# A change to a kernel

A Trainium2 kernel in raw Bass. Each change is traced through the code before it is run; then its result is given, and at the end why.

## The inputs

From the reference program:

~~~python
D_MODEL = 1024
BATCH = 1
SEQ = 256
DEPTH = 2
N_MIXERS = 2
N_GLA_LAYERS = (DEPTH + 1) // 2
N_SB_LAYERS = DEPTH // 2
D_FF = 2816
EPS = 1e-6
GLA_HEADS = 4
GLA_DK = D_MODEL // 2
GLA_DV = D_MODEL
GLA_HK = GLA_DK // GLA_HEADS
GLA_HV = GLA_DV // GLA_HEADS
GLA_GATE_RANK = 16
GLA_GATE_TAU = 16.0
GLA_CHUNK = 64
GLA_IN_COLS = GLA_DK + GLA_DK + GLA_DV + GLA_DV + GLA_GATE_RANK
SB_HEADS = 16
SB_HD = D_MODEL // SB_HEADS
SB_QBLOCK = 128
SB_IN_COLS = 3 * D_MODEL
DEPTH_2 = 1
N_META = 16
NORM_EPS = 1e-6
SSM_WIDTH = D_MODEL // 2
SSM_GROUP = 16
SSM_GROUPS = SSM_WIDTH // SSM_GROUP
SSM_STATE = 64
ML_WIDTH = D_MODEL
ML_HEADS = 4
ML_HEAD_DIM = ML_WIDTH // ML_HEADS
ML_CHUNK = 64
ML_CONV = 4
ML_QKV_BLOCK = 4
PEER_HEADS = 8
PEER_NKEYS = 128
PEER_EXPERTS = PEER_NKEYS * PEER_NKEYS
PEER_TOPK = 16
PEER_QDIM = 256
PEER_HALF = PEER_QDIM // 2
PEER_TOKEN_BLOCK = 256
IN_COLS = SSM_WIDTH + 2 * ML_WIDTH + 2 * D_MODEL
_drawn_inputs = setup_inputs
def setup_inputs(seed=0):
    out = dict(first_inputs(seed))
    for name, value in second_inputs(seed + 1).items():
        if name != "x":
            out[name + "_2"] = value
    return out
def setup_inputs(seed=0):
    import zlib
    import numpy as np
    out = dict(_drawn_inputs(seed))
    spreads = {}
    factors = {'ffn2_norm': 3.636,
     'gla_o_norm': 3.187,
     'ssm_a_re_2': 64.0,
     'ssm_a_im_2': 40.656,
     'ssm_log_dt_2': 42.64,
     'ssm_b_re_2': 51.456,
     'ssm_b_im_2': 51.44,
     'ssm_c_re_2': 53.32,
     'ssm_c_im_2': 53.64,
     'ssm_w_glu_2': 10.582,
     'ssm_b_glu_2': 178.587,
     'ml_conv_b_2': 3.092,
     'ml_norm_g_2': 4.697,
     'norm2_g_2': 5.113,
     'final_norm_g_2': 21.953,
     'ml_skip_2': 3.249}
    for name, (base, spread) in spreads.items():
        noise = np.random.default_rng([zlib.crc32(name.encode()), seed]).standard_normal(out[name].shape)
        drawn = base * np.exp(spread * noise) if base else spread * noise
        out[name] = __import__('jax').numpy.asarray(drawn.astype(out[name].dtype))
    for name, factor in factors.items():
        out[name] = (out[name] * factor).astype(out[name].dtype)
    return out
~~~

## The kernel

This version passes the check below. Parts that the changes do not touch are left out, as marked.

~~~python
from contextlib import ExitStack
import numpy as np
import concourse.bass as bass
from concourse import mybir
F32 = mybir.dt.float32
BF16 = mybir.dt.bfloat16
F32R = mybir.dt.float32r
U32 = mybir.dt.uint32
ACT = mybir.ActivationFunctionType
ALU = mybir.AluOpType
AX_X = mybir.AxisListType.X
P = 128
D = 1024
DC = D // P
SEQ = 256
META = 16
TOK = SEQ + META
# ... lines 18 to 32 left out
POOL_CONV_FROM = 12
S5_TURN = 6.283185
ML_H, ML_D = 4, 256
PE_H, PE_K, PE_N = 8, 16, 128
# ... lines 37 to 48 stand in the diff
WARM = 20
ROUND = 12582912.0
RAW = 6
SPLIT = 4
BODY = 12
def packet_plan():
    at, n = {}, 0
    for name, count in (
        ("ffn0", 3 * FT), ("gla_in", 24), ("gla_out", 8), ("ffn1", 3 * FT),
        ("ffn2", 3 * FT), ("sb_in", 24), ("sb_out", 8), ("ffn3", 3 * FT),
        ("w_in", 36), ("s5_glu", 2), ("s5_out", 4), ("ml_out", 8), ("w_out", 8),
        ("peer_q", 16),
# ... lines 61 to 64 left out
AT, PACKETS = packet_plan()
# ... lines 66 to 77 left out
GAIN = {n: i for i, n in enumerate(
# ... lines 79 to 105 left out
    return ap.unsqueeze(2).to_broadcast([ap.shape[0], ap.shape[1], n])
def bcast(ap, n):
    return ap.unsqueeze(1).to_broadcast([ap.shape[0], n, ap.shape[1]])
def raw_slot(k, n):
# ... lines 110 to 115 stand in the diff
    pe.matmul(out, w_hi, x_hi, start=start, stop=False, **kw)
    pe.matmul(out, w_hi, x_lo, start=False, stop=False, **kw)
    return pe.matmul(out, w_lo, x_hi, start=False, stop=stop, **kw)
def mm_packet(k, pe, n, out, t0=0, T=SEQ, kc=DC, col=0, chunks=None, arrives=None, leaves=None):
    hi, lo = (p.rearrange("p (c m) -> p c m", c=kc) for p in parts_of(k, n))
    for c in range(kc):
        if chunks is not None:
            pe.wait_ge(k.xl_ready, chunks + c + 1)
        if arrives is not None:
            pe.wait_ge(arrives[0], arrives[1] + c + 1)
        last = matmul3(pe, out, hi[:, c, col:col + 128], lo[:, c, col:col + 128],
                       k.xs[:, 0, c, t0:t0 + T], k.xs[:, 1, c, t0:t0 + T], c == 0, c == kc - 1)
        if leaves is not None and c < kc - 1:
            last.then_inc(leaves, 1)
    return last
# ... lines 131 to 137 stand in the diff
    else:
        act.wait_ge(k.tile_done, i * BODY + (n + 1))
        act.wait_ge(k.landed[m % RAW], i * (16 * BODY // RAW) + 16 * (m // RAW + 1))
    act.activation(parts_of(k, m)[0], raw_slot(k, m), ACT.Copy).then_inc(k.hi_done, 1)
def split(k, dve, c, src, t0=0, T=SEQ):
    k.dve(dve.tensor_copy(k.xs[:, 0, c, t0:t0 + T], src))
    k.dve.settle(dve)
    return dve.tensor_tensor(k.xs[:, 1, c, t0:t0 + T], src, k.xs[:, 0, c, t0:t0 + T].bitcast(F32), ALU.subtract)
def keep_warm(k, pe, count, bank=4, lo=0):
    for _ in range(count):
        pe.matmul(k.ps[:, bank, lo:512], k.zero_bf[:, 0:P], k.zero_bf[:, lo:512], start=True, stop=True)
# ... lines 149 to 154 left out
def gain_col(k, gain, c):
    return k.small["gains"][:, gain * DC + c:gain * DC + c + 1]
def norm_act(k, act, r, e, x, gain, between=lambda: None, late_first=True):
    if k.x_mode != "projected":
        for c in range(DC):
# ... lines 160 to 162 left out
            act.activation(k.xs[:, 0, c, 0:SEQ], src, ACT.Copy, scale=gain_col(k, gain, c)).then_inc(k.xh_ready, 1)
# ... lines 164 to 168 left out
    for i in range(4):
        if k.x_mode == "fed" and i % 2 == 0:
            act.wait_ge(k.xl_ready, DC * e + 2 * i + 4)
# ... lines 172 to 180 left out
    act.activation(k.rms[:, 0:SEQ], k.ps[:, 7, 0:SEQ], ACT.Sqrt, bias=k.eps, scale=1.0 / D).then_inc(k.rms_ready, 1)
# ... lines 182 to 185 left out
def copy_x(k, act, x):
    for h in range(2):
        act.activation(x[:, 4 * h:4 * h + 4, :], k.x_half(h), ACT.Copy).then_inc(k.x_copied, 1)
def mm_pair(k, pe, n0, outs, e, t0=0, T=SEQ):
    if k.x_mode == "projected":
        pe.wait_ge(k.xl_ready, DC * e + 2)
    for i, out in enumerate(outs):
        wait_packet(k, pe, n0 + i)
        hi, lo = (p.rearrange("p (c m) -> p c m", c=DC) for p in parts_of(k, n0 + i))
# ... lines 195 to 199 left out
    for i, out in enumerate(outs):
        hi = parts_of(k, n0 + i)[0].rearrange("p (c m) -> p c m", c=DC)
        for c in range(DC):
            if i == 0:
                pe.wait_ge(k.xl_ready, DC * e + c + 1)
            last = pe.matmul(out, hi[:, c, :], k.xs[:, 1, c, t0:t0 + T], start=False, stop=(c == DC - 1))
        last.then_inc(k.tile_done, 1)
def sum_bank(k, bank):
    return k.ps[:, bank, :].rearrange("p (a t) -> p a t", a=2)
def sum_squares(k, dve, r, bank=7, sq=None, t0=0):
    total = sum_bank(k, bank)
    sq = k.sq if sq is None else sq
    for i in range(1, 4):
# ... lines 213 to 217 left out
        else:
            dve.tensor_tensor(sq[:, 0:2, t0:t0 + SEQ], total, part, ALU.add).then_inc(k.sq_sum, 1)
# ... lines 220 to 222 left out
        last = pe.matmul(k.ps[:, 7, 0:SEQ], k.ones, k.sq[:, c, 0:SEQ], start=(c == 0), stop=(c == 1))
    last.then_inc(k.ss_ready, 1)
def norm_low(k, dve, e, x, gain):
    if k.x_mode == "projected":
        return
    for c in range(DC):
# ... lines 229 to 231 left out
        dve.scalar_tensor_tensor(out=k.xs[:, 1, c, 0:SEQ], in0=src, scalar=gain_col(k, gain, c),
                                 in1=k.xs[:, 0, c, 0:SEQ].bitcast(F32), op0=ALU.mult, op1=ALU.subtract
                                 ).then_inc(k.xl_ready, 1)
# ... lines 235 to 240 left out
        last = pe.matmul(k.ps[:, 6, t:t + 1], k.rstd[0:1, t * P:(t + 1) * P], k.ones[0:1, 0:1], start=True, stop=True)
# ... lines 242 to 252 left out
def columns_act(k, act, q):
    act.wait_ge(k.col_ss, q + 1)
    act.activation(k.rcol, k.ps[:, 5:7, 0], ACT.Sqrt, bias=k.eps, scale=1.0 / D).then_inc(k.col_rms, 1)
def columns_dve(k, dve, q, ready=None):
# ... lines 257 to 260 left out
    else:
        dve.reciprocal(k.rcol, k.rcol).then_inc(ready, 1)
        dve.wait_ge(ready, 1)
class Tiles:
    def __init__(self, k, engs):
        self.k, self.engs, self.base = k, engs, (k.dve_tiles, k.act_tiles)
        k.dve_tiles += engs.count("D")
# ... lines 268 to 271 left out
    def wait_emptied(self, pe, n):
        if self.engs[n] == "D":
            pe.wait_ge(self.k.dve_emptied, self.base[0] + self.engs[:n + 1].count("D"))
        else:
            pe.wait_ge(self.k.act_emptied, self.base[1] + self.engs[:n + 1].count("A"))
# ... lines 277 to 319 left out
    for engine in (block.scalar, block.vector, block.tensor):
# ... lines 321 to 328 left out
def weights_in(k, block, wstream):
    @block.sync
    def _(sp):
        for dst, src in k.first_loads:
            sp.dma_start(dst, src).then_inc(k.x_in, 16)
        for n in range(RAW):
# ... lines 335 to 349 stand in the diff
        def one(n, i=None):
            pool.wait_ge(k.hi_done, n + 1 if i is None else i * BODY + (n + 1))
            hi, lo = parts_of(k, n)
            pool.tensor_tensor(lo, raw_slot(k, n), hi.bitcast(F32), ALU.subtract).then_inc(k.lo_done, 1)
        turns = (last - first) // BODY
        if turns > 1:
            with pool.Fori(0, turns) as i:
                for j in range(BODY):
                    one(first + j, i)
        for n in range(first + BODY * turns if turns > 1 else first, last):
            one(n)
def s5_functions(k, act, part):
# ... lines 362 to 364 left out
    else:
# ... lines 366 to 369 left out
        act.activation(k.s5_half, k.s5_theta, ACT.Sin, scale=0.5).then_inc(k.s5_act, 1)
def s5_steps(k, dve):
# ... lines 372 to 427 left out
    def folded(p, c):
        def step():
            dve.scalar_tensor_tensor(out=es[:, c, :], in0=ec[:, c, :], scalar=ROUND, in1=es[:, c, :],
                                     op0=ALU.subtract, op1=ALU.subtract).then_inc(k.s5_turns, 1)
# ... lines 432 to 438 left out
def s5_table(k, act, p):
# ... lines 440 to 444 left out
    act.activation(es, es, ACT.Sin, scale=-S5_TURN)
    act.activation(ec, ec, ACT.Sin, bias=k.quarter, scale=-S5_TURN).then_inc(k.s5_made, 1)
def feed_forward(k, block, q, gain, packet, at_end=lambda dve: None):
# ... lines 448 to 458 left out
    def _(act):
        def first_parts():
            if packet == 0:
                for n in range(SPLIT):
                    act.wait_ge(k.landed[n], 16)
                    act.activation(parts_of(k, n)[0], raw_slot(k, n), ACT.Copy).then_inc(k.hi_done, 1)
        norm_act(k, act, r, e, x, gain, between=first_parts)
# ... lines 466 to 483 left out
    def _(dve):
# ... lines 485 to 487 left out
        def one(b, f, n_gate, n_up, first=False):
            dve.wait_ge(k.tile_done, n_gate)
# ... lines 490 to 492 left out
            dve.wait_ge(k.tile_done, n_up)
# ... lines 494 to 501 left out
            dve.tensor_tensor(hl, h, hh.bitcast(F32), ALU.subtract).then_inc(k.h_ready, 1)
# ... lines 503 to 511 left out
        for b in range(4):
            if b < 3:
                dve.wait_ge(k.y_done, 3 * q + b + 1)
            else:
                dve.wait_ge(k.tile_done, packet + 3 * FT)
            yb = y[:, b, :].rearrange("p (a t) -> p a t", a=2)
            dve.scalar_tensor_tensor(out=yb, in0=yb, scalar=0.5, in1=x[:, 2 * b:2 * b + 2, :],
                                     op0=ALU.mult, op1=ALU.add).then_inc(k.x_added, 1)
    @block.tensor
    def _(pe):
        def half(w, b, n, wait):
            pe.wait_ge(k.lo_done, wait)
            hi, lo = (p.rearrange("p (c m) -> p c m", c=DC) for p in parts_of(k, n))
# ... lines 525 to 527 left out
            last.then_inc(k.tile_done, 1)
        def down(b, n, wait, f, stop=False):
            pe.wait_ge(k.h_ready, f)
            pe.wait_ge(k.lo_done, wait)
            hi, lo = parts_of(k, n)
# ... lines 533 to 538 left out
            last.then_inc(k.tile_done, 1)
# ... lines 540 to 546 left out
        half(1, 1, packet + 3, packet + 4)
        down(0, packet + 4, packet + 5, base + 1)
        with pe.Fori(0, (FT - 2) // 4) as i:
            for j in range(4):
                n = packet + 5 + 3 * j
# ... lines 552 to 555 left out
        n = packet + 3 * FT - 1
        down((FT - 1) % 2, n, n + 1, base + FT, stop=True)
    k.x_mode, k.late = "fed", packet + 3 * FT - 1
    k.x_made = [(k.x_added, 4 * q + c // 2 + 1) for c in range(DC)]
# ... lines 560 to 566 stand in the diff
    k.copies += DC
    tile = lambda n: k.ps[:, bank[n], 0:SEQ]
    late = 5
    @block.tensor
    def _(pe):
        for n in range(8):
            if n == 0:
                pe.wait_ge(ready, count - DC + 1 if by_chunk else count)
            wait_packet(k, pe, packet + n)
            arrives = (ready, count - DC) if n == 0 and by_chunk else None
            mm_packet(k, pe, packet + n, tile(n), arrives=arrives, leaves=k.xs_free if n == 7 else None
                      ).then_inc(k.tile_done, 1)
    @block.scalar
    def _(act):
        def copy(n):
            act.wait_ge(k.dve_emptied, base + n + 1)
            if n >= 6:
                act.wait_ge(k.xl_ready, DC * e + n + 1)
            act.activation(k.x[:, n, META:TOK], tile(n), ACT.Copy).then_inc(k.x_copied, 1)
        def high(c):
# ... lines 587 to 592 stand in the diff
            copy(n)
            for step in beside[n:n + 1]:
                step(act)
        for c in range(6):
            high(c)
        refill(k, act, packet + 6)
# ... lines 599 to 603 left out
    def _(dve):
        def add(n):
            dve.wait_ge(k.tile_done, packet + n + 1)
            dve.tensor_tensor(tile(n), tile(n), k.x[:, n, META:TOK], ALU.add).then_inc(k.dve_emptied, 1)
        def rest(c):
            dve.wait_ge(k.xh_ready, DC * e + c + 1)
            dve.scalar_tensor_tensor(out=k.xs[:, 1, c, 0:SEQ], in0=tile(c), scalar=gain_col(k, gain, c),
                                     in1=k.xs[:, 0, c, 0:SEQ].bitcast(F32), op0=ALU.mult, op1=ALU.subtract
# ... lines 612 to 617 stand in the diff
        for c in range(late, DC):
            rest(c)
    k.x_mode, k.late = "projected", packet + 7
def wide_packets(k, pe, n0, banks, free):
    for j in range(4):
# ... lines 623 to 625 left out
        hi, lo = (p.rearrange("p (c m) -> p c m", c=2) for p in parts_of(k, n0 + j))
        for t in range(2):
            for i in range(2):
                c = 2 * j + i
                last = matmul3(pe, k.ps[:, banks[t], :], k.xs[:, 0, c, t * P:(t + 1) * P],
                               k.xs[:, 1, c, t * P:(t + 1) * P], hi[:, i, :], lo[:, i, :], c == 0, c == DC - 1)
        last.then_inc(k.tile_done, 1)
def gated_linear_attention(k, block, gain):
    x = k.x[:, :, META:TOK]
    sm, ps = k.small, k.ps
    r, e0, cq = k.norms, k.early, k.turns
# ... lines 637 to 659 left out
    tiles = Tiles(k, ["D"] * 20)
    p0 = AT["gla_in"]
    bank = [4, 5, 2, 3] + [n % 4 for n in range(4, 8)]
    k.copies += 2
    copies = k.copies
    for engine in (block.scalar, block.vector, block.tensor):
        engine(lambda e: e.wait_ge(k.small_in, 16 * len(k.small_loads)))
    @block.scalar
    def _(act):
# ... lines 669 to 673 left out
        k.act(act.activation(az, az, ACT.Exp, scale=-1.0))
# ... lines 675 to 691 left out
        def root(i):
# ... lines 693 to 697 left out
            act.activation(q, q, ACT.Exp, scale=-0.5).then_inc(k.gla_rms, 1)
# ... lines 699 to 705 left out
        def high(h):
            act.wait_ge(k.gla_normed, h + 1)
            act.wait_ge(k.tile_done, p0 + 24)
# ... lines 709 to 718 left out
    def _(dve):
# ... lines 720 to 738 left out
        for n in range(4):
            dve.wait_ge(k.tile_done, p0 + n + 1)
# ... lines 741 to 753 left out
        for n in range(4, 8):
            dve.wait_ge(k.tile_done, p0 + n + 1)
            dve.tensor_tensor(ks[:, n - 4, :], ps[:, bank[n], 0:SEQ], rstd, ALU.mult).then_inc(k.dve_emptied, 1)
        turned_dve(k, dve, cq)
        for half in range(2):
            dve.wait_ge(k.tile_done, p0 + 8 + 4 * (half + 1))
# ... lines 760 to 763 left out
        def empty(n):
            dve.wait_ge(k.tile_done, p0 + 17 + n)
# ... lines 766 to 798 left out
        def rest(h):
            dve.wait_ge(k.gla_high, h + 1)
            hi, lo = (k.xs[:, i, 2 * h:2 * h + 2, 0:SEQ] for i in range(2))
            dve.tensor_tensor(lo, o[:, h, :].rearrange("p (e t) -> p e t", e=2), hi.bitcast(F32), ALU.subtract
                              ).then_inc(k.mix_ready, 2)
# ... lines 804 to 814 left out
        dve.wait_ge(k.tile_done, p0 + 24)
# ... lines 816 to 825 left out
    def _(pe):
        def tile(n):
            f = n if n < 8 else n - 4
            tiles.wait_free(pe, f)
            wait_packet(k, pe, p0 + n)
            mm_packet(k, pe, p0 + n, ps[:, f % 4, 0:SEQ]).then_inc(k.tile_done, 1)
# ... lines 832 to 853 left out
        def scores(h):
            b = ps[:, 4 + h % 2, :]
            pe.wait_ge(k.gla_qk, 5 * (h + 1))
            if h >= 2:
                pe.wait_ge(k.gla_st, h - 1)
            q = lambda i: eq[:, h, C * i:C * (i + 1)]
            kk = lambda i, lo, n: ek[:, h, off[i] + lo:off[i] + lo + n]
            pe.matmul(b[0:C, 0:C], kk(0, 0, C), q(0), start=True, stop=True)
            pe.matmul(b[:, C:2 * C], kk(1, 0, P), q(1), start=True, stop=True)
            pe.matmul(b[:, 2 * C:3 * C], kk(2, 0, P), q(2), start=True, stop=True)
            pe.matmul(b[:, 3 * C:4 * C], kk(3, 0, P), q(3), start=True, stop=True)
            pe.matmul(b[0:C, 4 * C:5 * C], kk(2, P, C), q(2), start=True, stop=True)
            pe.matmul(b[:, 5 * C:6 * C], kk(3, P, P), q(3), start=True, stop=True).then_inc(k.gla_s, 1)
# ... lines 867 to 900 left out
def stick_breaking(k, block, gain):
    x = k.x[:, :, META:TOK]
    ps = k.ps
    r, e0, cq = k.norms, k.early, k.turns
# ... lines 905 to 912 left out
    tiles = Tiles(k, ["D"] * 20)
    p0 = AT["sb_in"]
# ... lines 915 to 920 left out
    bank = lambda h: (4, 5, 0, 1)[h % 4]
    @block.scalar
    def _(act):
        norm_act(k, act, r, e0, x, gain, between=lambda: s5_functions(k, act, 0))
# ... lines 925 to 934 left out
        def weights(g):
# ... lines 936 to 938 left out
            act.activation(w[:, g % 2, :], ps[:, bank(g), 0:N3], ACT.Exp).then_inc(k.sb_exp, 1)
# ... lines 940 to 955 left out
    def _(dve):
# ... lines 957 to 959 left out
        def beside(most):
# ... lines 961 to 971 left out
        for n in range(16):
            dve.wait_ge(k.tile_done, p0 + n + 1)
# ... lines 974 to 996 left out
        for half in range(2):
            dve.wait_ge(k.tile_done, p0 + 16 + 4 * (half + 1))
# ... lines 999 to 1007 left out
        dve.tensor_tensor(k.both_gains, gains[:, GAIN["final"] * DC:(GAIN["final"] + 1) * DC],
                          gains[:, GAIN["norm1"] * DC:(GAIN["norm1"] + 1) * DC], ALU.mult).then_inc(k.gains_made, 1)
        for h in range(2, SB_H + 2):
# ... lines 1011 to 1017 left out
            if h >= 2 and (h - 2) % 2 == 1:
                g = h - 2
                dve.wait_ge(k.sb_av, g + 1)
                split(k, dve, g // 2, ps[:, 6 + (g // 2) % 2, 0:SEQ]).then_inc(k.mix_ready, 1)
    @block.tensor
    def _(pe):
# ... lines 1024 to 1026 left out
        for n in range(2, 16):
            tiles.wait_free(pe, n)
            wait_packet(k, pe, p0 + n)
            mm_packet(k, pe, p0 + n, ps[:, tile_bank[n], 0:SEQ]).then_inc(k.tile_done, 1)
# ... lines 1031 to 1143 left out
def input_and_states(k, block, final, gain):
    ps, sm = k.ps, k.small
    r, e0 = k.norms, k.early
# ... lines 1147 to 1160 left out
    p0 = AT["w_in"]
    tiles = k.in_tiles = Tiles(k, ["D"] * 36)
    cw = sm["conv_w"].rearrange("p (c m) -> p c m", c=DC)
    bank = [5, 4, 0, 2] + [(1, 0, 2)[n % 3] for n in range(32)]
# ... lines 1165 to 1169 left out
    def _(act):
        between_act(k, act, r, e0, final)
        for n in range(36):
# ... lines 1173 to 1176 left out
            if 0 <= c < DC:
# ... lines 1178 to 1180 left out
                act.activation(k.xc[:, c, :], k.xm[:, c, 0:TOK], ACT.Identity, bias=sm["conv_b"][:, c:c + 1],
                               scale=cw[:, c, 0:1])
# ... lines 1183 to 1269 left out
        def tile(n):
            if n >= 5:
                tiles.wait_emptied(pe, n - 3)
            wait_packet(k, pe, p0 + n)
            t0, T = (0, TOK) if n < 12 else (META, SEQ)
            mm_packet(k, pe, p0 + n, ps[:, bank[n], 0:T], t0, T).then_inc(k.tile_done, 1)
# ... lines 1276 to 1309 left out
def convolve(k, block, first, last):
    @block.gpsimd
    def _(pool):
        def low(n):
            pool.wait_ge(k.hi_done, n + 1)
            hi, lo = parts_of(k, n)
            pool.tensor_tensor(lo, raw_slot(k, n), hi.bitcast(F32), ALU.subtract).then_inc(k.lo_done, 1)
# ... lines 1317 to 1350 left out
def mlstm(k, block):
    ps, sm = k.ps, k.small
# ... lines 1353 to 1386 left out
    def _(act):
        act.wait_ge(k.s5_h, S5_C)
        for c in range(DC):
            act.wait_ge(k.ml_qkv, 2 * c + 1)
            act.activation(q_all[:, c, :], ps[:, (2 * c) % 5, 0:TOK], ACT.Copy).then_inc(k.act_emptied, 1)
        act.preload_act_table(ACT.Sigmoid)
        for j in range(4):
            act.wait_ge(k.tile_done, pg + j // 2 + 1)
# ... lines 1395 to 1411 left out
        def decays(h):
# ... lines 1413 to 1416 left out
            for i, (lo, n) in enumerate(spans):
                act.activation(part(dm[:, b], i, n), ps[0:n, b, asks[i] - META:SEQ], ACT.Exp, bias=ccol[0:n, i, h:h + 1],
                               scale=-1.0)
            act.activation(em[:, b, :], ps[:, b, SEQ:2 * SEQ], ACT.Exp, scale=-1.0).then_inc(k.ml_exp, 1)
        def inverse(h):
# ... lines 1422 to 1425 left out
            act.activation(d, d, ACT.Exp, scale=-1.0).then_inc(k.ml_inv, 1)
        def root(h):
# ... lines 1428 to 1431 left out
            act.activation(q, q, ACT.Exp, scale=-0.5).then_inc(k.ml_rms, 1)
# ... lines 1433 to 1450 left out
    def _(dve):
# ... lines 1452 to 1459 left out
        def gated(j):
# ... lines 1461 to 1463 left out
            split(k, dve, j, yg[:, j, :]).then_inc(k.s5_yg, 1)
        def s5_out(n):
            dve.wait_ge(k.tile_done, po + n // 2 + 1)
# ... lines 1467 to 1475 left out
        dve.wait_ge(k.tile_done, AT["w_in"] + 36)
        for j in range(4):
            dve.wait_ge(k.s5_gelu, j + 1)
            split(k, dve, j, y[:, j, :]).then_inc(k.s5_ys, 1)
# ... lines 1480 to 1483 left out
        dve.wait_ge(k.tile_done, pg + 2)
# ... lines 1485 to 1499 left out
        dve.tensor_tensor(bb[R, :], gf[R, :], mx[R, :], ALU.add).then_inc(k.ml_dve, 1)
# ... lines 1501 to 1506 left out
        for s, (lo, n) in enumerate(spans):
# ... lines 1508 to 1544 left out
        def normed(h):
# ... lines 1546 to 1563 left out
            for e in range(2):
                c = 2 * h + e
                dve.tensor_tensor(k.xs[:, 1, c, 0:SEQ], k.sig[:, c, :], k.xs[:, 0, c, 0:SEQ].bitcast(F32), ALU.subtract
                                  ).then_inc(k.mix_ready, 1)
# ... lines 1568 to 1582 left out
    def _(pe):
# ... lines 1584 to 1600 left out
        for n in range(2):
# ... lines 1602 to 1607 left out
            last.then_inc(k.tile_done, 1)
# ... lines 1609 to 1630 left out
        def s5_out(n):
# ... lines 1632 to 1639 left out
            last.then_inc(k.tile_done, 1)
        s5_out(0)
        for s, (lo, n) in enumerate(spans):
# ... lines 1643 to 1650 left out
        for s, (lo, n) in enumerate(spans):
# ... lines 1652 to 1661 left out
        def scores(h):
            q = lambda e, lo, hi: q_all[:, 2 * h + e, lo:hi]
            kk = lambda e, i: k_all[:, 2 * h + e, spans[i][0]:spans[i][0] + spans[i][1]]
            if h >= 2:
                pe.wait_ge(k.ml_sT, h - 1)
            for i, (lo, n) in enumerate(spans):
                for e in range(2):
                    last = pe.matmul(part(ps[:, 2 + h % 2], i, n), kk(e, i), q(e, asks[i], TOK), start=(e == 0), stop=(e == 1),
                                     skip_group_check=True)
            last.then_inc(k.ml_s, 1)
# ... lines 1672 to 1714 left out
def mix_out(k, block, ins):
    packet = AT["ml_out"]
    ps = k.ps
# ... lines 1718 to 1722 left out
    def _(pe):
        for n in range(8):
            wait_packet(k, pe, packet + n)
            mm_packet(k, pe, packet + n, ps[:, n, 0:SEQ], arrives=None if n else (k.mix_ready, sums - DC),
                      leaves=k.xs_free if n == 7 else None).then_inc(k.tile_done, 1)
    @block.scalar
    def _(act):
        act.dma_start(k.peer_gain, bcast_rows(ins["rows"], 0)).then_inc(k.rows_in, 16)
        act.dma_start(k.peer_keys, ins["keys"]).then_inc(k.keys_in, 16)
        def high(c):
# ... lines 1733 to 1735 left out
            act.activation(k.xs[:, 0, c, 0:SEQ], ps[:, c, 0:SEQ], ACT.Copy).then_inc(k.mix_high, 1)
# ... lines 1737 to 1744 left out
    def _(dve):
        def total(n):
            dve.wait_ge(k.tile_done, packet + n + 1)
# ... lines 1748 to 1750 left out
            dve.tensor_tensor(b, b, k.sig[:, 8 + n, :], ALU.add).then_inc(k.mix_sum, 1)
        def rest(c):
            dve.wait_ge(k.mix_high, c + 1)
            dve.tensor_tensor(k.xs[:, 1, c, 0:SEQ], ps[:, c, 0:SEQ], k.xs[:, 0, c, 0:SEQ].bitcast(F32), ALU.subtract
                              ).then_inc(k.mix_ready, 1)
        dve.wait_ge(k.sig_made, 3)
        for n in range(7):
            total(n)
        for c in range(late):
            rest(c)
# ... lines 1761 to 1767 stand in the diff
    r, e0, cq = k.norms, k.early, k.columns
    k.norms += 1
    k.early += 1
# ... lines 1771 to 1775 left out
    p0 = AT["peer_q"]
# ... lines 1777 to 1802 left out
    @block.scalar
    def _(act):
        norm_act(k, act, None, e0, x, gain, late_first=False)
# ... lines 1806 to 1825 stand in the diff
            act.wait_ge(k.pr_g, g + 1)
            act.activation(gate[:, g % 2, :], gate[:, g % 2, :], ACT.Exp, accum_out=total[:, g % 2:g % 2 + 1]
                           ).then_inc(k.pr_e, 1)
        def slot(n):
# ... lines 1830 to 1835 left out
            k.act(act.activation(w[:, b, s:s + 1], acts[:, b, s:s + 1], ACT.Copy, scale=gate[:, b, s:s + 1]))
# ... lines 1837 to 1839 left out
            act.activation(diag[:, n % 4, :], k.ident, ACT.Copy, scale=w[:, b, s:s + 1]).then_inc(k.px_diag, 1)
            if s == PE_EXP_AT and g + 1 < GROUPS:
                exponentials(g + 1)
        def finish(t):
# ... lines 1844 to 1849 left out
            act.activation(rms[:, t:t + 1], rms[:, t:t + 1], ACT.Sqrt, bias=k.eps, scale=1.0 / D).then_inc(k.px_rms, 1)
        def store(t):
            halves = ((0, 512), (512, D)) if t else ((0, D),)
            for i, (lo, hi) in enumerate(halves):
                act.wait_ge(k.px_out, 2 * t + (i + 1 if t else 2))
                act.dma_start(out[t * P:(t + 1) * P, lo:hi], res[:, t, lo:hi]).then_inc(k.stored, 16)
        for n in range(PE_TILES_FIRST):
            tile(n)
            if n % 2 and n > 1:
                scores(n // 2)
            if n == 5:
                exponentials(0)
        for n in range(SLOTS):
            g, s = n // PE_K, n % PE_K
            if n - PE_EVICT_LAG in PE_TILE_AT:
                tile(PE_TILE_AT[n - PE_EVICT_LAG])
            m = PE_TILE_AT.get(n - PE_SCORES_LAG - 1, 0)
# ... lines 1867 to 1873 stand in the diff
                finish(0)
            if g == PE_H and s == 7:
                store(0)
        act.preload_act_table(ACT.Sqrt)
        finish(1)
        store(1)
        act.wait_ge(k.stored, 48)
    @block.tensor
# ... lines 1882 to 1889 stand in the diff
                pe.wait_ge(k.pr_sc, 2 * (h - 1))
            for t in range(2):
                for i in range(2):
# ... lines 1893 to 1899 stand in the diff
                                    x[:, c, t * P:(t + 1) * P], k.ident)
            last.then_inc(k.pr_t, 1)
        def begin(t):
# ... lines 1903 to 1917 left out
        for n in range(PE_TILES_FIRST):
            tile(n)
            if n == 1:
# ... lines 1921 to 1924 left out
                pe.wait_ge(k.col_rms, cq + 1)
                turn(0, 6)
            elif n % 2:
                scores(n // 2)
        pe.wait_ge(k.pr_ht, 1)
        begin(0)
        for n in range(SLOTS):
            if n in PE_TILE_AT:
                tile(PE_TILE_AT[n])
            m = PE_TILE_AT.get(n - PE_SCORES_LAG, 0)
            if m % 2:
                scores(m // 2)
            if n == 6 * PE_K:
                turn(1, 2)
                begin(1)
# ... lines 1940 to 1949 stand in the diff
                pool.wait_ge(k.px_ids, g + 1 + (g > 0))
            if n == 8:
                pool.wait_ge(k.px_ids, 2)
            if n == NS - 1:
                pool.wait_ge(k.col_rms, cq + 1)
# ... lines 1955 to 1967 stand in the diff
        sum_squares(k, dve, r)
        columns_dve(k, dve, cq, k.pr_rcol)
# ... lines 1970 to 1976 stand in the diff
        def sub_keys(t, h):
            half = lambda i: sc[:, t, h, i * PE_N:(i + 1) * PE_N]
            scratch = lambda i: wk[:, i, :]
            def both(step):
# ... lines 1981 to 1987 stand in the diff
            yield lambda: both(lambda i: dve.max(val[:, i, 8:16], scratch(i)))
            yield lambda: k.dve(dve.tensor_tensor(cand.rearrange("p (a b) -> p a b", a=16), spread(val[:, 0:1, :].rearrange("p a b -> p (a b)"), 16),
                                                  bcast(val[:, 1, :], 16), ALU.add))
# ... lines 1991 to 1993 left out
        def experts(b, lo, hi):
            n = hi - lo
            o = flat(one)[:, 0:2 * n * PE_K].rearrange("p (a b) -> p a b", b=PE_K)
            a = abf[:, :, lo:hi]
            yield lambda: (k.dve(dve.tensor_scalar(ab[:, 0, lo:hi], ci[:, lo:hi], 4, None, ALU.logical_shift_right)),
                           k.dve(dve.tensor_scalar(ab[:, 1, lo:hi], ci[:, lo:hi], 15, None, ALU.bitwise_and)))
            yield lambda: k.dve(dve.tensor_copy(a, ab[:, :, lo:hi]))
# ... lines 2001 to 2009 left out
            yield lambda: dve.tensor_copy(ids[:, b, lo:hi], sel[:, 0, lo:hi]).then_inc(k.px_ids, 1)
        def apart(g):
            if g >= 2:
                dve.wait_ge(k.px_diag, PE_K * (g - 1))
            dve.tensor_scalar(gate[:, g % 2, :], cv, cv[:, 0:1], None, ALU.subtract).then_inc(k.pr_g, 1)
# ... lines 2015 to 2079 left out
def name_semaphores(k, sem):
    (k.lo_done, k.xl_ready, k.tile_done, k.hi_done, k.xh_ready, k.sq_ready, k.ss_ready,
# ... lines 2082 to 2084 left out
     k.rows_in, k.keys_in, k.stored) = (
        sem(n) for n in """lo_done xl_ready tile_done hi_done xh_ready sq_ready ss_ready rms_ready turned
# ... lines 2087 to 2093 left out
    (k.sb_z, k.sb_sp, k.sb_ln, k.sb_log, k.sb_av, k.sb_exp, k.sb_w) = (
        sem(n) for n in """sb_z sb_sp sb_ln sb_log sb_av sb_exp sb_w""".split())
# ... lines 2096 to 2099 left out
    (k.ml_conv, k.ml_bd, k.ml_xc, k.ml_qkv, k.ml_gate, k.ml_act, k.ml_gf, k.ml_dve, k.ml_mb,
     k.ml_den, k.ml_exp, k.ml_hz, k.ml_ss, k.ml_s, k.ml_sq, k.ml_rms, k.ml_vcopied, k.ml_vt,
     k.ml_vtc, k.ml_cc, k.ml_num, k.ml_sT, k.ml_inv, k.ml_tap, k.ml_kc, k.ml_gv, k.ml_o, k.mix_sum, k.mix_high, k.xs_free, k.x_copied, k.y_done, k.meta_scaled, k.meta_high, k.meta_summed, k.sq_sum, k.gla_normed, k.gla_high) = (
        sem(n) for n in """ml_conv ml_bd ml_xc ml_qkv ml_gate ml_act ml_gf ml_dve ml_mb ml_den ml_exp ml_hz
        ml_ss ml_s ml_sq ml_rms ml_vcopied ml_vt ml_vtc ml_cc ml_num ml_sT ml_inv ml_tap ml_kc ml_gv ml_o mix_sum mix_high xs_free x_copied y_done meta_scaled meta_high meta_summed sq_sum gla_normed gla_high""".split())
    (k.pr_s, k.pr_sc, k.pr_rcol, k.pr_t, k.pr_ht, k.pr_g, k.pr_e, k.pr_gate, k.pr_sqdone, k.px_bank) = (
        sem(n) for n in """pr_s pr_sc pr_rcol pr_t pr_ht pr_g pr_e pr_gate pr_sqdone px_bank""".split())
    (k.px_dot, k.px_diag, k.px_free, k.px_ids, k.px_rms, k.px_out) = (
        sem(n) for n in """px_dot px_diag px_free px_ids px_rms px_out""".split())
def build_program(nc, ins, out, upto=99, probe=None):
    with ExitStack() as ctx:
        k = Shared()
        name_semaphores(k, lambda n: ctx.enter_context(nc.semaphore(n)))
# ... lines 2113 to 2125 stand in the diff
        k.stage = {e: 0 for e in k.stage_sem}
        k.dve = Counted(ctx.enter_context(nc.semaphore("dve_steps")))
        k.act = Counted(ctx.enter_context(nc.semaphore("act_steps")))
        k.pool = Counted(ctx.enter_context(nc.semaphore("pool_steps")))
        k.x_mode, k.late = "loaded", None
        k.copies = k.frees = 0
        k.norms = k.early = k.columns = k.turns = k.mixes = k.dve_tiles = k.act_tiles = 0
# ... lines 2133 to 2156 left out
        low = k.arena.at
# ... lines 2158 to 2160 left out
        block = ctx.enter_context(nc.Block())
# ... lines 2162 to 2186 left out
        if upto >= 6:
# ... lines 2188 to 2194 left out
            k.xc = take(DC, TOK)
            k.xc_end = k.arena.at
            k.taps = k.sig[:, DC:3 * DC, :].rearrange("p c t -> p (c t)")[:, 0:12 * TOK].rearrange(
                "p (b j t) -> p b j t", b=4, j=3)
# ... lines 2199 to 2205 stand in the diff
            k.arena.width = width
        k.arena.at = low
        k.peer_keys, k.peer_gain = take(16, PE_N), take(D)
        if upto >= 8:
            mix_out(k, block, ins)
        if upto >= 9:
            peer(k, block, GAIN["norm2"], ins, out)
# ... lines 2213 to 2215 left out
def lay_out(a):
# ... lines 2217 to 2235 left out
    parts = [
# ... lines 2237 to 2241 left out
    wstream = np.concatenate([np.stack(p) if isinstance(p, list) else p for p in parts])
# ... lines 2243 to 2259 left out
    chunks = lambda w: w.reshape(-1, P, w.shape[-1]).transpose(1, 0, 2).reshape(P, -1)
# ... lines 2261 to 2296 left out
~~~

## The check

Each version is built for the chip and then run in the instruction-level simulator with its race detector on. The run must end, and the outputs must be finite and agree with the reference within bounds. A version can fail by a data race, a semaphore race, a deadlock, NaN or inf, wrong values, a read of memory that it has not written, or a refusal by the build. The simulator fills memory that was never written with NaN and refuses most reads of bytes that still belong to an earlier tile.

## Change 1, to the kernel above

~~~diff
--- before.py
+++ after.py
@@ -37,12 +37,10 @@
 HK = PE_H * PE_K
 PE_SLOTS = 8
 PE_EXP_AT = 5
-PE_LOW_FIRST = 7
-PE_TILES_FIRST = 7
+PE_TILES_FIRST = 6
 PE_TILE_AT = {6 + 6 * i: PE_TILES_FIRST + i for i in range(16 - PE_TILES_FIRST)}
 PE_EVICT_LAG = 3
 PE_SCORES_LAG = 5
-PE_LOW_LAG = 12
 EPS = 1e-6
 EXP_AND_LN = "natural_log_exp_and_others"
 TWO_PI = 2 * np.pi
@@ -110,6 +108,13 @@
     return k.raw[:, n % RAW, :]
 def parts_of(k, n):
     return k.split[:, n % SPLIT, 0, :], k.split[:, n % SPLIT, 1, :]
+def query_slot(k, n):
+    p0 = AT["peer_q"]
+    if n < RAW or n == 15:
+        return raw_slot(k, p0 + n % 15)
+    if n < RAW + 2 * SPLIT:
+        return k.over_split[:, (p0 + (n - RAW) // 2) % SPLIT, (n - RAW) % 2, :]
+    return k.over_h[:, :]
 def wait_packet(k, pe, n):
     pe.wait_ge(k.lo_done, n + 1)
 def matmul3(pe, out, w_hi, w_lo, x_hi, x_lo, start, stop, **kw):
@@ -131,7 +136,7 @@
 def refill(k, act, n, i=None):
     m = n + SPLIT
     if i is None:
-        if m >= PACKETS:
+        if m >= AT["peer_q"]:
             return
         act.wait_ge(k.tile_done, n + 1)
         act.wait_ge(k.landed[m % RAW], 16 * (m // RAW + 1))
@@ -335,15 +340,23 @@
             sp.dma_start(k.raw[:, n, :], wstream[n]).then_inc(k.landed[n], 16)
         for dst, src in k.small_loads:
             sp.dma_start(dst, src).then_inc(k.small_in, 16)
-        full = PACKETS // RAW
+        p0, last = AT["peer_q"], AT["peer_q"] + RAW
+        full = last // RAW
         with sp.Fori(1, full) as i:
             for s in range(RAW):
                 sp.wait_ge(k.lo_done, (i - 1) * RAW + (s + 1))
                 sp.dma_start(k.raw[:, s, :], wstream[bass.ds(i * RAW + s, 1)].rearrange("a p m -> p (a m)")
                              ).then_inc(k.landed[s], 16)
-        for n in range(full * RAW, PACKETS):
+        for n in range(full * RAW, last):
             sp.wait_ge(k.lo_done, n - RAW + 1)
             sp.dma_start(k.raw[:, n % RAW, :], wstream[n]).then_inc(k.landed[n % RAW], 16)
+        for j in range(2 * SPLIT):
+            if j % 2 == 0:
+                sp.wait_ge(k.tile_done, p0 - SPLIT + j // 2 + 1)
+            sp.dma_start(query_slot(k, RAW + j), wstream[last + j]).then_inc(k.query_in[j], 16)
+        sp.dma_start(query_slot(k, 14), wstream[p0 + 14]).then_inc(k.query_in[8], 16)
+        sp.wait_ge(k.tile_done, p0 + 1)
+        sp.dma_start(query_slot(k, 15), wstream[p0 + 15]).then_inc(k.query_in[9], 16)
 def low_parts(k, block, first, last):
     @block.gpsimd
     def _(pool):
@@ -560,7 +573,7 @@
     k.x_chunk = lambda c: y[:, c // 2, (c % 2) * SEQ:(c % 2 + 1) * SEQ]
     k.x_pair = lambda i: y[:, i, :].rearrange("p (a t) -> p a t", a=2)
     k.x_half = lambda h: y[:, 2 * h:2 * h + 2, :].rearrange("p b (a t) -> p (b a) t", a=2)
-def add_projection(k, block, packet, ready, count, bank, gain, beside=(), by_chunk=False):
+def add_projection(k, block, packet, ready, count, bank, gain, beside=(), by_chunk=False, whole=False):
     tiles = Tiles(k, ["D"] * 8)
     e, frees, base = k.early, k.frees, tiles.base[0]
     k.frees += DC - 1
@@ -587,6 +600,10 @@
             if c < DC - 1:
                 act.wait_ge(k.xs_free, frees + c + 1)
             act.wait_ge(k.dve_emptied, base + c + 1)
+            if whole:
+                act.activation(k.over_xs[:, 0, c, 0:SEQ], tile(c), ACT.Copy, scale=gain_col(k, gain, c)
+                               ).then_inc(k.xl_ready, 1)
+                return
             act.activation(k.xs[:, 0, c, 0:SEQ], tile(c), ACT.Copy, scale=gain_col(k, gain, c)).then_inc(k.xh_ready, 1)
         for n in range(6):
             refill(k, act, packet + n)
@@ -612,6 +629,9 @@
                                      ).then_inc(k.xl_ready, 1)
         for n in range(7):
             add(n)
+        if whole:
+            add(7)
+            return
         for c in range(late):
             rest(c)
         add(7)
@@ -1761,7 +1781,7 @@
         total(7)
         for c in range(late, DC):
             rest(c)
-    add_projection(k, block, AT["w_out"], k.mix_ready, k.mixes, tuple(range(DC)), GAIN["norm2"], by_chunk=True)
+    add_projection(k, block, AT["w_out"], k.mix_ready, k.mixes, tuple(range(DC)), GAIN["norm2"], by_chunk=True, whole=True)
 def peer(k, block, gain, ins, out):
     ps = k.ps
     x = k.x[:, :, META:TOK]
@@ -1806,20 +1826,17 @@
         act.preload_act_table(ACT.Sqrt)
         def tile(n):
             if n >= 4:
-                refill(k, act, p0 + n)
-                act.wait_ge(k.pr_s, (n - 4) // 2 + 1)
+                act.wait_ge(k.pr_s, 2 * ((n - 4) // 2 + 1))
             act.wait_ge(k.tile_done, p0 + n + 1)
             act.activation(qT[:, n % 4, :], ps[:, n % 4, 0:SEQ], ACT.Copy).then_inc(k.act_emptied, 1)
-            if n < 4:
-                if n == 1:
-                    columns_act(k, act, cq)
-                    scores(0)
-                refill(k, act, p0 + n)
+            if n == 1:
+                columns_act(k, act, cq)
+                scores(0)
         def scores(h):
-            act.wait_ge(k.pr_s, h + 1)
             if h == 0:
                 act.wait_ge(k.pr_rcol, 1)
             for t in range(2):
+                act.wait_ge(k.pr_s, 2 * h + t + 1)
                 act.activation(sc[:, t, h, :], ps[:, 4 + h % 2, t * 256:(t + 1) * 256], ACT.Copy,
                                scale=k.rcol[:, t:t + 1]).then_inc(k.pr_sc, 1)
         def exponentials(g):
@@ -1867,7 +1884,7 @@
             if m % 2:
                 scores(m // 2)
             if n == 4 * PE_K:
-                act.wait_ge(k.lo_done, PACKETS)
+                act.wait_ge(k.tile_done, PACKETS)
                 act.dma_start(last_row, bcast_rows(ins["rows"], 1)).then_inc(k.rows_in, 16)
             slot(n)
             if g == PE_H and s == 3:
@@ -1882,8 +1899,17 @@
     def _(pe):
         def tile(n):
             tiles.wait_free(pe, n)
-            wait_packet(k, pe, p0 + n)
-            mm_packet(k, pe, p0 + n, ps[:, n % 4, 0:SEQ], chunks=None if n else DC * e0).then_inc(k.tile_done, 1)
+            if n < RAW:
+                pe.wait_ge(k.landed[(p0 + n) % RAW], 16 * ((p0 + n) // RAW + 1))
+            else:
+                pe.wait_ge(k.query_in[n - RAW], 16)
+            w = query_slot(k, n).rearrange("p (c m) -> p c m", c=DC)
+            for c in range(DC):
+                if n == 0:
+                    pe.wait_ge(k.xl_ready, DC * e0 + c + 1)
+                last = pe.matmul(ps[:, n % 4, 0:SEQ], w[:, c, :], k.over_xs[:, 0, c, 0:SEQ],
+                                 start=(c == 0), stop=(c == DC - 1))
+            last.then_inc(k.tile_done, 1)
         def scores(h):
             tiles.wait_emptied(pe, 2 * h + 1)
             if h >= 2:
@@ -1893,7 +1919,7 @@
                     last = pe.matmul(ps[:, 4 + h % 2, t * 256 + i * P:t * 256 + (i + 1) * P],
                                      qT[:, (2 * h + i) % 4, t * P:(t + 1) * P], keys[:, 2 * h + i, :],
                                      start=True, stop=True)
-            last.then_inc(k.pr_s, 1)
+                last.then_inc(k.pr_s, 1)
         def turn(t, first):
             for c in range(DC):
                 last = pe.transpose(ps[:, first + c // 4, (c % 4) * P:(c % 4 + 1) * P],
@@ -1940,10 +1966,6 @@
             slot(n)
     @block.gpsimd
     def _(pool):
-        def low(n):
-            pool.wait_ge(k.hi_done, n + 1)
-            hi, lo = parts_of(k, n)
-            pool.tensor_tensor(lo, raw_slot(k, n), hi.bitcast(F32), ALU.subtract).then_inc(k.lo_done, 1)
         for n in range(SLOTS):
             g, b, s = n // PE_K, (n // PE_K) % 2, n % PE_K
             if s == 0:
@@ -1955,13 +1977,9 @@
                 pool.wait_ge(k.pr_sqdone, 1)
             if n >= NS:
                 pool.wait_ge(k.px_free, n - NS + 1)
-            if n - PE_LOW_LAG in PE_TILE_AT and PE_TILE_AT[n - PE_LOW_LAG] + SPLIT < 16:
-                low(p0 + PE_TILE_AT[n - PE_LOW_LAG] + SPLIT)
             pool.indirect_dma_start(ring[n % NS], None, ins["uv_tab"],
                                     bass.IndirectOffsetOnAxis(ap=ids[:, b, s:s + 1], axis=0)
                                     ).then_inc(k.px_in[n % NS], 16)
-            if 1 <= n <= PE_TILES_FIRST + SPLIT - PE_LOW_FIRST:
-                low(p0 + PE_LOW_FIRST + n - 1)
     @block.vector
     def _(dve):
         norm_low(k, dve, e0, x, gain)
@@ -1970,7 +1988,7 @@
         def hidden(t, first):
             dve.wait_ge(k.pr_t, t + 1)
             if t:
-                dve.wait_ge(k.lo_done, PACKETS)
+                dve.wait_ge(k.tile_done, PACKETS)
             dve.scalar_tensor_tensor(out=ht[t].rearrange("p (a b) -> p a b", a=2), in0=ps[:, first:first + 2, :],
                                      scalar=k.rcol[:, t:t + 1], in1=gain_row.rearrange("p (a b) -> p a b", a=2),
                                      op0=ALU.mult, op1=ALU.mult).then_inc(k.pr_ht, 1)
@@ -1981,7 +1999,7 @@
                 for i in range(2):
                     k.dve(step(i))
             def begin():
-                dve.wait_ge(k.pr_sc, 2 * h + 2)
+                dve.wait_ge(k.pr_sc, 2 * h + t + 1)
                 both(lambda i: dve.max(val[:, i, 0:8], half(i)))
             yield begin
             yield lambda: both(lambda i: dve.match_replace(scratch(i), val[:, i, 0:8], half(i), -3e38))
@@ -2113,13 +2131,18 @@
         width = 32700
         k.arena = Arena(ctx.enter_context(nc.sbuf_tensor("arena", [P, width], F32)), width)
         k.raw = ctx.enter_context(nc.sbuf_tensor("raw", [P, RAW, D], F32))
-        k.split = ctx.enter_context(nc.sbuf_tensor("split", [P, SPLIT, 2, D], F32R))
-        k.xs = ctx.enter_context(nc.sbuf_tensor("xs", [P, 2, DC, TOK], F32R))
-        k.h = ctx.enter_context(nc.sbuf_tensor("h", [P, 2, 2, SEQ], F32R))
         k.ps = ctx.enter_context(nc.psum_tensor("ps", [P, 8, 512], F32))
         k.zero_bf = ctx.enter_context(nc.sbuf_tensor("zero_bf", [P, 512], BF16))[:, :]
         k.w_gk2 = ctx.enter_context(nc.sbuf_tensor("w_gk2_sb", [GLA_RANK, GLA_H * P], F32))
         k.b_if = ctx.enter_context(nc.sbuf_tensor("b_if_sb", [2 * ML_H, 1], F32))
+        k.query_in = [ctx.enter_context(nc.semaphore(f"query_in{j}")) for j in range(10)]
+        with ExitStack() as parts:
+            k.split = parts.enter_context(nc.sbuf_tensor("split", [P, SPLIT, 2, D], F32R))
+            k.xs = parts.enter_context(nc.sbuf_tensor("xs", [P, 2, DC, TOK], F32R))
+            k.h = parts.enter_context(nc.sbuf_tensor("h", [P, 2, 2, SEQ], F32R))
+        k.over_split = ctx.enter_context(nc.sbuf_tensor("over_split", [P, SPLIT, 2, D], F32))
+        k.over_xs = ctx.enter_context(nc.sbuf_tensor("over_xs", [P, 2, DC, TOK], F32))
+        k.over_h = ctx.enter_context(nc.sbuf_tensor("over_h", [P, D], F32))
         k.landed = [ctx.enter_context(nc.semaphore(f"landed{s}")) for s in range(RAW)]
         k.px_in = [ctx.enter_context(nc.semaphore(f"px_in{s}")) for s in range(PE_SLOTS)]
         k.stage_sem = {e: ctx.enter_context(nc.semaphore(f"stage_{e}")) for e in ("pe", "act", "dve")}
@@ -2199,7 +2222,7 @@
             k.arena.at, k.arena.width = tables, top
             input_and_states(k, block, GAIN["final"], GAIN["norm1"])
             convolve(k, block, AT["w_in"] + POOL_CONV_FROM, AT["s5_out"] + 2)
-            low_parts(k, block, AT["s5_out"] + 2, AT["peer_q"] + PE_LOW_FIRST)
+            low_parts(k, block, AT["s5_out"] + 2, AT["peer_q"])
         if upto >= 7:
             k.arena.at, k.arena.width = low, top
             mlstm(k, block)
~~~

### Trace

1. The hunks in diff order.
- Constants: `PE_TILES_FIRST` 7 to 6; `PE_LOW_FIRST` and `PE_LOW_LAG` removed.
- `query_slot`: places query packets in `raw`, `over_split` and `over_h`.
- `refill`: stops at `AT["peer_q"]`.
- `weights_in`: shorter raw stream, then ten extra DMAs on `query_in[0..9]`.
- `add_projection(whole=)`: ACT writes `over_xs` plane 0 and increments `xl_ready`; DVE's `rest` is skipped. `mix_out` passes `whole=True`.
- `peer` ACT: refills dropped; `pr_s` counted twice per head, one wait per half; `last_row` waits on `tile_done`.
- `peer` PE: plain F32 matmul from `query_slot`; `pr_s` incremented inside the `t` loop.
- `peer` Pool: `low` removed. `peer` DVE: `hidden` waits on `tile_done`; `begin` waits on `2 * h + t + 1`.
- `build_program`: three tensors released and overlaid by F32 ones. `low_parts` ends at `peer_q`.

2. Packet numbers. FT = 22, so the starts are ffn0 0, gla_in 66, gla_out 90, ffn1 98, ffn2 164, sb_in 230, sb_out 254, ffn3 262, w_in 328, s5_glu 364, s5_out 366, ml_out 370, w_out 378, peer_q 386, and `PACKETS` is 402. With `last` = 392, `full` = 65, so the loop covers packets 6 to 389 and the tail covers 390 and 391. The tail waits for `lo_done` 385 and 386. `low_parts` over 368..385 brings `lo_done` to exactly 386; 18 // 12 = 1 turn, so the straight loop from `first` runs. No wait lacks its increment here.

3. Do PE's waits on `landed` agree? Tile 0 is packet 386, slot 2, waiting 16 * 65; slot 2 received packets 2, 8, ..., 386, which is 65 DMAs. Tile 4 is packet 390, slot 0, waiting 16 * 66; packets 0, 6, ..., 390 are 66. They agree, each at the full count.

4. Are the reused slots free? For j = 0, 1 the target is split slot 386 % 4 = 2, last held by packet 382; `sp.wait_ge(k.tile_done, p0 - SPLIT + j // 2 + 1)` is 383, which is that packet's completion. At j = 6 the slot is 1, packet 385, wait 386. `refill` with m at least 386 returns, so ACT writes no later packet there. Tile 15 uses raw slot 2 again, after `tile_done` 387, the end of tile 0. Tile n waits `query_in[n - RAW]`: 6 gives 0, 13 gives 7, 14 gives 8, 15 gives 9. `over_h` is filled after `tile_done` 386; the last printed user of `h` is the feed-forward, long done. Any peer alias of `h` would be set in lines left out.

5. The overlay. split is 4*2*1024*4 = 32768 bytes, xs 2*8*272*4 = 17408, h 4096; the three new tensors have the same sizes in the same order, so a stack allocator returns the same addresses. `over_xs[:, 0, c, 0:SEQ]` is thus the old high plane. F32 stationary and moving operands in SBUF are ordinary for matmul, and the DMA and ACT writers name the same F32 tensors.

6. Does the `whole` path order its accesses? `high(c)` waits `xs_free` for c < 7 and `dve_emptied` base + c + 1, so PE has left that chunk. `xl_ready` moves from DVE to ACT, with eight increments, 8e + 1 to 8e + 8. `copy(6)` waits 8e + 7, which now needs `high(6)` earlier on ACT itself. The old `rest(6)` also needed `high(6)` through `xh_ready`, so the left-out order must already place it first; no self-deadlock. PE tile 0 waits each chunk in turn; its first write to bank 0 follows `high(0)`, and ACT's `copy(0)` precedes that.

7. The pass through `peer`. `tile(4)` on ACT waits 2 * 1 = 2 and `tile(6)` waits 4, both halves of heads 0 and 1. The new `PE_TILE_AT` is {6: 6, 12: 7, ..., 60: 15}; ACT evicts tile 15 at slot 63, before its `tile_done` wait for 402 at slot 64. PE issues tile 15 at 60 and turns at 96. Head 7 is scored at PE slot 65, ACT slot 66, ahead of group 7 at slot 112. Removing `low` from Pool loses only `hi_done` and `lo_done` traffic, whose printed waits were moved. Counts close.

8. The split `pr_s` is the remaining place. PE runs, for each t, two matmuls into `ps[:, 4 + h % 2, t * 256 + i * P:...]`, and then `last.then_inc(k.pr_s, 1)` now stands inside the t loop. ACT runs `act.wait_ge(k.pr_s, 2 * h + t + 1)` and reads `ps[:, 4 + h % 2, t * 256:(t + 1) * 256]`. Take h = 0: both halves are in bank 4, columns 0..255 and 256..511, 512 fp32 being the whole bank. After t = 0, `pr_s` is 1 and ACT may start the read of columns 0..255. PE goes on at once to write columns 256..511 of bank 4, on all 128 partitions.

9. Does anything hold PE between the halves? Inside the t loop there is only the matmul and its increment; the wait `pe.wait_ge(k.pr_sc, 2 * (h - 1))` stands before the loop and concerns head h - 2. Does anything hold ACT? Its wait for t = 0 is satisfied at 2h + 1; for h = 0 there is also `pr_rcol`, which says nothing about the second half. The old code incremented once after both halves, and ACT waited h + 1, so no read met a write. The bytes are disjoint, but the Trainium skill's PSUM page states that a TensorE write and a ScalarE read in one bank and quadrant at the same time collide whatever the columns, and that guarding must be by bank.

10. Could the later heads escape? For h = 1 the bank is 5 and for h = 2 bank 4 again; the same two lines apply to all eight heads. Where ACT has its queue clear, as it may at `scores(1)` after `tile(3)`, PE's second pair of F32 matmuls immediately follows the increment ACT waits for, so overlap is likely as well as permitted. The unchanged `copy(n)` shows the discipline: it waits `xl_ready` for n >= 6 although ACT and DVE would then only read that bank together.

11. The remaining places. `begin` waits `pr_sc` 2h + t + 1, matching ACT's order of increments. Before head h, PE waits for both ACT reads of head h - 2, so reuse between heads is safe. `hidden(1)` and `last_row` wait for `tile_done` 402, when PE has read every raw slot.

12. Weighing: streaming, overlay and counts close on the printed lines. The fault is PE's t = 1 score matmuls and ACT's t = 0 read in one PSUM bank with no order between them, from the first heads onward. The forecast is a failure reported as a PSUM bank conflict; the remaining doubt is whether the checker treats disjoint columns of one bank as a conflict.

Verdict before the run: it fails with a data race (chance of passing: 22 in 100).

### Result

The version failed with a data race.

~~~text
PsumBankConflict: PSUM bank conflict (core 0): Activation READ(ps) and the earlier PE WRITE(ps) both use PSUM bank 4, partitions 0-31, and nothing orders them: the earlier instruction is PE instruction #9553 and engine Activation is only synchronized with PE instructions through #9551.
Prior Instruction I-11864 :  PE Matmult out=[dt.float32@ps_set+2432:[[4096, 128], [1, 128]]] in=[dt.float32@arena_set+7604:[[32700, 128], [1, 128]], dt.float32@arena_set+25396:[[32700, 128], [1, 128]]] start_tensor_calc=True stop_tensor_calc=True tile_size=(128, 128) tile_position=(0, 0)  update:S[pr_s]++1
Current Instruction I-9893 : ACT Activation wait:S[pr_s]>=1 out=[dt.float32@arena_set+26036:[[32700, 128], [1, 256]]] in=[dt.float32@ps_set+2048:[[4096, 128], [1, 256]], 0, dt.float32@arena_set+5382:[[32700, 128], [1, 1]], 0] func=ActivationFunctionType.Copy  update:S[pr_sc]++1
~~~

## Trying a fix

Steps 8 and 9 found it. PE #9553 (I-11864) writes the second half of bank 4; ACT's I-9893 reads the first after `pr_s` reaches 1, covering PE only through #9551. Its wait must cover both halves: 2h + 2. Other printed `pr_s` waits count whole heads.

~~~diff
--- before.py
+++ after.py
@@ -1837,5 +1837,5 @@
                 act.wait_ge(k.pr_rcol, 1)
             for t in range(2):
-                act.wait_ge(k.pr_s, 2 * h + t + 1)
+                act.wait_ge(k.pr_s, 2 * h + 2)
                 act.activation(sc[:, t, h, :], ps[:, 4 + h % 2, t * 256:(t + 1) * 256], ACT.Copy,
                                scale=k.rcol[:, t:t + 1]).then_inc(k.pr_sc, 1)
~~~

PE adds 2 to `pr_s` per head without waiting for ACT's reads of that head, so 2h + 2 is reachable and follows its last matmul. The `pr_sc` wait still guards reuse two heads later, and DVE may still start each token half by `pr_sc`. No count or space changes. The doubt is a fault hidden later in `peer`, such as an alias in left-out lines whose order rested on the removed Pool work. Chance of passing: 83 in 100.

The patched version passed the check.

The matmul in the message, #9553, writes only the last quarter of bank 4: its offset 2432 is 384 columns past the bank's start at 2048, so it is the second matmul of t = 1 and not the whole second half. The pass confirms that the read is now ordered behind all four score matmuls of its head; it was not run on a chip. The patch cures the fault. ACT gives up reading the first half while PE fills the second, and the odd values of `pr_s` free nobody. One increment after the t loop, with both ACT waits counted per head, would give the same order. DVE's start per half through `pr_sc` remains.

## Why change 1 failed

The deciding rule is on the Trainium skill's PSUM page: engines are kept apart by bank and quadrant, not by address. Before the change, one `pr_s` increment behind both halves, with ACT waiting `h + 1`, protected these reads. The same page measured a TensorE write beside a ScalarE read on one bank and quadrant as a collision error, disjoint columns included, and colliding reads as mostly returning wrong data, so on a chip this read is at risk whenever the two overlap in time; this version itself was not run on a chip.

The trace in hindsight. The forecast was right, and steps 8 and 9 decided it. Step 6 leaned on left-out lines for where `high(6)` stands in ACT's order, and step 4 left possible peer aliases of `h` open. The doubt in step 12 is settled: the checker counts disjoint columns of one bank as a conflict. The patched version keeps the query streaming and the overlay, and its run named no second fault.

To carry over. When a semaphore is split so that a reader starts on half of a PSUM tile, check whether the writer's remaining matmuls go to the same bank and 32-partition quadrant; disjoint columns do not separate TensorE from ScalarE or VectorE.
